# A change to a kernel

A Trainium2 kernel in Tile. Each change is traced through the code before it is run; then its result is given, and at the end why.

## The inputs

From the reference program:

~~~python
D_MODEL = 2048
BATCH = 1
SEQ = 256
DEPTH = 2
N_A_LAYERS = DEPTH // 2
N_B_LAYERS = DEPTH - N_A_LAYERS
NORM_EPS = 1e-6
RWKV_HEAD_SIZE = 64
RWKV_HEADS = D_MODEL // RWKV_HEAD_SIZE
DECAY_LORA = 96
AAA_LORA = 96
MV_LORA = 64
GN_EPS = 64e-5
NSA_HEADS = 16
NSA_GROUPS = 4
NSA_REP = NSA_HEADS // NSA_GROUPS
NSA_HEAD_DIM = D_MODEL // NSA_HEADS
NSA_WIDTH = NSA_HEADS * NSA_HEAD_DIM
KV_WIDTH = NSA_GROUPS * NSA_HEAD_DIM
N_BRANCH = 3
CMP_BLOCK = 32
CMP_STRIDE = 16
CMP_HIDDEN = 256
SEL_BLOCK = 64
SEL_TOP_N = 16
WINDOW = 512
Q_BLOCK = 64
ROPE_DIM = NSA_HEAD_DIM // 4
ROPE_THETA = 500000.0
NEG_INF = -1e30
FORCE_BONUS = 1e4
kernel_name = 'hybrid_rwkv7_nsa_yoco'
_drawn_inputs = setup_inputs
def setup_inputs(seed: int = 0) -> dict:
    key = jax.random.key(seed)
    ks = jax.random.split(key, 32)
    D = D_MODEL
    na, nb = N_A_LAYERS, N_B_LAYERS
    nv = max(na - 1, 0)
    nrm = lambda i, shape, s: jax.random.normal(ks[i], shape, jnp.float32) * s
    return {
        'x': nrm(0, (BATCH, SEQ, D), 1.0),
        'a_norm_g': 1.0 + nrm(1, (na, D), 0.02),
        'a_mu': jax.random.uniform(ks[2], (na, 6, D), jnp.float32),
        'a_w_rkvz': nrm(3, (na, 4, D, D), D ** -0.5),
        'a_w0': jax.random.uniform(ks[4], (na, D), jnp.float32, minval=-6.0, maxval=0.0),
        'a_w1': nrm(5, (na, D, DECAY_LORA), D ** -0.5),
        'a_w2': nrm(6, (na, DECAY_LORA, D), 0.1 * DECAY_LORA ** -0.5),
        'a_a0': nrm(7, (na, D), 0.1),
        'a_a1': nrm(8, (na, D, AAA_LORA), D ** -0.5),
        'a_a2': nrm(9, (na, AAA_LORA, D), 0.1 * AAA_LORA ** -0.5),
        'a_v0': nrm(10, (nv, D), 0.1),
        'a_v1': nrm(11, (nv, D, MV_LORA), D ** -0.5),
        'a_v2': nrm(12, (nv, MV_LORA, D), 0.1 * MV_LORA ** -0.5),
        'a_k_k': 0.85 + nrm(13, (na, D), 0.02),
        'a_k_a': 1.0 + nrm(14, (na, D), 0.02),
        'a_r_k': nrm(15, (na, RWKV_HEADS, RWKV_HEAD_SIZE), 0.1),
        'a_ln_g': 1.0 + nrm(16, (na, D), 0.02),
        'a_ln_b': nrm(17, (na, D), 0.02),
        'a_w_o': nrm(18, (na, D, D), D ** -0.5),
        'kv_norm_g': 1.0 + nrm(19, (D,), 0.02),
        'kv_w': nrm(20, (D, 6 * KV_WIDTH), D ** -0.5),
        'cmp_pe': nrm(21, (2, CMP_BLOCK, NSA_HEAD_DIM), 0.1),
        'cmp_w1': nrm(22, (2, CMP_BLOCK * NSA_HEAD_DIM, CMP_HIDDEN), (CMP_BLOCK * NSA_HEAD_DIM) ** -0.5),
        'cmp_w2': nrm(23, (2, CMP_HIDDEN, NSA_HEAD_DIM), CMP_HIDDEN ** -0.5),
        'b_norm_g': 1.0 + nrm(24, (nb, D), 0.02),
        'b_w_in': nrm(25, (nb, D, 2 * NSA_WIDTH + N_BRANCH * NSA_HEADS), D ** -0.5),
        'b_gate_b': nrm(26, (nb, N_BRANCH * NSA_HEADS), 0.1),
        'b_w_o': nrm(27, (nb, NSA_WIDTH, D), NSA_WIDTH ** -0.5),
        'final_g': 1.0 + nrm(28, (D,), 0.02),
    }
def setup_inputs(seed=0):
    import zlib
    import numpy as np
    out = dict(_drawn_inputs(seed))
    spreads = {}
    factors = {'a_norm_g': 2.949,
     'a_w1': 8.0,
     'a_w2': 8.0,
     'a_a0': 2.905,
     'a_a1': 3.117,
     'a_a2': 3.094,
     'a_k_k': 8.0,
     'a_k_a': 5.961,
     'a_ln_g': 6.762,
     'a_ln_b': 6.572,
     'kv_norm_g': 8.0,
     'cmp_pe': 3.892,
     'b_norm_g': 8.0,
     'b_gate_b': 8.0,
     'final_g': 2.738}
    for name, (base, spread) in spreads.items():
        noise = np.random.default_rng([zlib.crc32(name.encode()), seed]).standard_normal(out[name].shape)
        drawn = base * np.exp(spread * noise) if base else spread * noise
        out[name] = jnp.asarray(drawn.astype(out[name].dtype))
    for name, factor in factors.items():
        out[name] = (out[name] * factor).astype(out[name].dtype)
    return out
~~~

## The kernel

This version passes the check below. Parts that the changes do not touch are left out, as marked.

~~~python
import math
from contextlib import ExitStack
import numpy as np
import concourse.bass as bass
import concourse.tile as tile
from concourse import mybir
from concourse._compat import with_exitstack
F32 = mybir.dt.float32
F32R = mybir.dt.float32r
AF = mybir.ActivationFunctionType
OP = mybir.AluOpType
AX = mybir.AxisListType
PSUM = bass.MemoryType.PSUM
T, D, NK = 256, 2048, 16
LORA = 96
CH = 64
NCH = T // CH
DECAY = math.exp(-0.5)
NEG = -1e30
NCMP = 15
# ... lines 21 to 24 left out
def _layout():
# ... lines 26 to 28 left out
    f["ident"] = np.eye(128)
# ... lines 30 to 53 left out
        parts.append(v)
        off += v.shape[1]
    return cols, np.ascontiguousarray(np.concatenate(parts, 1))
COLS, BLOB = _layout()
RAWB, AHEAD, SPLB = 5, 3, 2
HS, HSK = 300, 4
W1D, CXG = 5, 1
# ... lines 61 to 67 stand in the diff
PACES, PACE, HOLD = (0.0, 1.8, 0.9, 0.9), [0.0], [False]
FILL = (3, 4, 4, 0, 0, 5, 4, 0, 4, 0, 4, 4)
FILLO, LASTFILL = 4, 36
QZ = (0, 25, 24, 1, 2, 23, 22, 21, 3, 20, 19, 18, 4, 17, 16, 15, 14, 13, 12, 11, 10)
SQG, XPG, W2G = 0, 1, 0
ZB = 8
KS, KD = 3, 3
# ... lines 75 to 78 left out
AB = dict(PF=(3,4))
# ... lines 80 to 83 left out
PRI = dict(chPE=0, chE=100, srPE=0, srE=0, skPE=0, skE=0, stE=0, atPE=1000, atE=0, cpPE=0, w=0, mx=0)
# ... lines 85 to 89 left out
    def add(self, gen):
        self.bg.append([gen, self.t, None])
# ... lines 92 to 125 left out
class Weights:
# ... lines 127 to 134 left out
    def add(self, ap, per, queue=True):
        n, cols = ap.shape[1:]
        self.pieces.append((ap, per))
        p = len(self.pieces) - 1
        units = [(p, u) for u in range(n // per)]
        if queue:
            self.queue(units)
        return units
# ... lines 143 to 157 left out
    def get(self):
        self.ensure(self.taken + self.ahead + 1)
        self.taken += 1
        return self.hl.pop(0)
    def low(self, n=99):
        while self.due and n:
            n -= 1
            lv, src, hv, eng = self.due.pop(0)
            eng.tensor_tensor(lv, src, hv.bitcast(F32), op=OP.subtract)
    def ensure(self, n):
        while self.split < min(n, len(self.order)):
# ... lines 169 to 174 left out
            src = self.raw[p][0][:, u * per:(u + 1) * per, :]
# ... lines 176 to 178 left out
            eng = self.nc.gpsimd if self.split in self.on_pool else self.nc.vector
            self.nc.scalar.activation(hv, src, AF.Copy)
            self.due.append((lv, src, hv, eng))
# ... lines 182 to 189 left out
def hybrid_kernel(ctx: ExitStack, tc: tile.TileContext, a: dict, out: bass.AP):
    nc = tc.nc
    V, S, G, PE = nc.vector, nc.scalar, nc.gpsimd, nc.tensor
    sch = Sched()
    class Ranked:
        def __init__(self, engine, key):
            self.engine, self.offset = engine, PRI[key]
        def __getattr__(self, name):
# ... lines 198 to 200 left out
            def call(*args, **kw):
                with tc.high_priority(offset=self.offset):
                    return fn(*args, **kw)
# ... lines 204 to 207 left out
    dram = ctx.enter_context(tc.tile_pool(name="dram", bufs=1, space=bass.MemoryType.DRAM))
    role, turn = {}, {}
    def banks(**kw):
        role.update(kw)
        for n in kw:
# ... lines 213 to 216 left out
            pool.tile([128, 512 if kind == "bank" else 1024], F32, name=f"{kind}{n}", bufs=1)
        return pool
    psum = open_psum([("bank", n) for n in range(8)])
    pair_tile = lambda n: psum.tile([128, 1024], F32, name=f"pair{n}", bufs=1)
    def accp(name="acc"):
        n = turn.get(name, 0)
# ... lines 223 to 226 left out
    vd = dram.tile([NK, 128, T], F32, name="vd")
    zd = dram.tile([NK, 128, T], F32, name="zd")
    def store_heads(d, nb, tt, t, eng):
        for i in range(2):
            dst = bass.AP(tensor=d.tensor, offset=d.offset + 4 * nb * 128 * T + (2 * tt + i) * CH,
                          ap=[[T, 64], [64 * T, 8], [1, 64]])
            eng.dma_start(dst, t[64 * i:64 * i + 64, :].rearrange("p (n d) -> p n d", d=64))
    W = Weights(tc, wpool, RAWB, AHEAD)
    W.raw_pool = rawp
    win = a["b_w_in"][0]
    wr, wk, wv, wz = [a["a_w_rkvz"][0, i] for i in range(4)]
    def by_rows(w, k0, nk, c0, cols):
        return w[k0 * 128:(k0 + nk) * 128, c0:c0 + cols].rearrange("(k p) c -> p k c", p=128)
    def rows(w, c0, cols, queue=True):
        return [u for k in range(0, NK, 2) for u in W.add(by_rows(w, k, 2, c0, cols), 1, queue)]
    def cols128(w, c0):
        for q in range(2):
            W.add(by_rows(w, 8 * q, 8, c0, 128), 4)
    for q in range(4):
        for k in (4 * q, 4 * q + 2):
            first, second = [W.add(wv[(k + i) * 128:(k + i + 1) * 128, 0:1024].rearrange("p (u c) -> p u c", u=2), 1, False)
                             for i in range(2)]
            third = W.add(by_rows(wv, k, 2, 1024, 512), 1, False)
            W.queue(first + third + second)
        for w1 in (a["a_w1"][0], a["a_a1"][0]):
            W.add(by_rows(w1, 4 * q, 4, 0, LORA), 4)
    rows(wv, 1536, 512)
    ZK = [("z", 0)] + [("k", j) for j in range(8)] + [("z", 1)] + [("k", j) for j in range(8, 12)] + [("z", 2)] \
        + [("k", j) for j in range(12, 16)] + [("z", 3)]
    for nm, i in ZK:
        if nm == "z":
# ... lines 258 to 265 stand in the diff
    for n, side in enumerate("LR"):
        ow[side] = [u for k in range(0, NK, 4) for u in W.add(by_rows(a["a_w_o"][0], k, 4, 256 * n, 256), 2, False)]
    for nb, k0, k1 in OSEQ + ((3, 0, 16),):
        W.queue(ow[nb][k0 // 2:k1 // 2] if nb in ("L", "R") else ow[nb][k0:k1])
    kvw = a["kv_w"]
    w1_upto = lambda k: max(0, (k - W1D) * NK // (NK - W1D))
    QB0 = [13, 9, 6, 3, 0, 16]
    for j in range(2):
        rows(kvw, 512 * j, 512)
        w1 = [u for q in range(8) for u in W.add(by_rows(a["cmp_w1"][j], 4 * q, 4, 0, HID), 2, False)]
        for k, u in enumerate(rows(kvw, 1024 + 1024 * j, 512, False)):
# ... lines 277 to 279 left out
    for ph in QZ:
        if ph < 10:
            c0 = 128 * QB0[ph]
            rows(win, c0, 128 * QB0[ph - 1] - c0 if ph else 2096 - c0)
        else:
            cols128(win, 2096 + 128 * (ph - 10))
    if APOOL:
        W.on_pool.update(range(len(W.order) - 9 * 16, len(W.order), APOOL))
    for u in range(NK - 2, -1, -2):
        W.queue(W.add(by_rows(a["b_w_o"][0], u, 2, 0, 512), 1, False)[::-1])
    for n in range(1, 3):
        rows(a["b_w_o"][0], 512 * n, 512)
    for k in range(0, NK, 4):
        W.add(by_rows(a["b_w_o"][0], k, 4, 1536, 256), 2)
    W.kept_from = len(W.order)
    for k in range(0, NK, 4):
        W.add(by_rows(a["b_w_o"][0], k, 4, 1792, 256), 2)
# ... lines 297 to 300 left out
    xn = ph1.tile([128, NK, T + 1], F32, name="xn")
    xx = ph1.tile([128, NK, T], F32, name="xx")
# ... lines 303 to 307 left out
    def load_x(tt, c0, c1):
        nc.sync.dma_start(xt[:, tt, c0:c1], a["x"][0, tt * 128:(tt + 1) * 128, c0:c1])
# ... lines 310 to 319 left out
    ident = C("ident")
# ... lines 321 to 340 left out
    def square(tt, c0, c1, i, eng):
        sl = xt[:, tt, c0:c1]
        if eng is S:
            S.activation(sq[:, :c1 - c0], sl, AF.Square, accum_out=ss[:, tt, i:i + 1])
        else:
            V.scalar_tensor_tensor(sqv[:, :c1 - c0], sl, 1.0, sl, op0=OP.mult, op1=OP.mult, accum_out=ss[:, tt, i:i + 1])
# ... lines 347 to 361 left out
            h = mixp.tile([128, T], F32R, name="mh", bufs=NK)
            l = mixp.tile([128, T], F32R, name="ml", bufs=NK)
# ... lines 364 to 371 left out
        V.tensor_tensor(l, src, h.bitcast(F32), op=OP.subtract)
# ... lines 373 to 380 left out
    def turn_x(kp):
        px = accp("tp")
# ... lines 383 to 389 left out
    def keep_warm(n, src=None):
# ... lines 391 to 396 left out
    def scale(tt, c0, c1):
# ... lines 398 to 401 left out
        S.activation(sl, sl, AF.Copy, scale=rs[:, tt, 1:2])
# ... lines 403 to 429 left out
        W.hold = True
# ... lines 431 to 465 left out
        W.hold = False
    def prep(kp):
        if kp == 2:
            banks(tp=(6,))
        px = turned_x[kp] if kp < 2 else turn_x(kp)
# ... lines 471 to 522 left out
    N256, N512 = 109.0, 216.0
    def need(key):
        if key not in mixed:
            sch.require(lambda: key in mixed)
        return mixed[key]
    def rows_step(ps, nm, k, w, ncols, ends=(0, NK - 1), tts=(0, 1)):
        wh, wl = w
        mh, ml = need((nm, k))
# ... lines 531 to 538 left out
    def rows_block(ps, nm, ncols, down=False, last=False):
# ... lines 540 to 544 left out
    def cols_step(o, nm, q, first=True, **kw):
        wh, wl = W.get()
        for s in range(4):
            k = 4 * q + s
            mh, ml = need((nm, k))
# ... lines 550 to 553 left out
    def cols_block(nm, o):
        for q in range(4):
            yield from cols_step(o, nm, q)
# ... lines 557 to 605 left out
    late = tc.alloc_tile_pool(name="late", bufs=1, side="right")
# ... lines 607 to 620 left out
    def stage_k(j):
        PE, V, S, G = Ranked(nc.tensor, "skPE"), Ranked(nc.vector, "skE"), Ranked(nc.scalar, "skE"), Ranked(nc.gpsimd, "skE")
# ... lines 623 to 629 left out
        at = sp[:, SPW - 256:]
# ... lines 631 to 640 left out
        S.activation(sqk, pk, AF.Square, scale=KK[:, j:j + 1])
# ... lines 642 to 653 left out
        S.activation(thw, thw, AF.Copy, scale=0.5, bias=0.5)
# ... lines 655 to 666 left out
        S.activation(pinv, cum, AF.Exp, scale=DECAY)
        an, f = tmp("an"), tmp("f")
        S.activation(an, tha, AF.Copy, scale=-0.5, bias=-0.5)
        S.activation(f, tha, AF.Identity, scale=KAH[:, j:j + 1], bias=KAM[:, j:j + 1])
        V.tensor_tensor(f, ksb, f, op=OP.mult)
# ... lines 672 to 675 left out
        V.tensor_tensor(an, nk, an, op=OP.mult)
        S.activation(kr, f, AF.Copy, scale=RK[:, j:j + 1])
# ... lines 678 to 694 left out
        for odd in range(2):
            for q in range(2):
# ... lines 697 to 700 left out
                src = blocks[r0:r0 + 32].rearrange("p n (e s) -> p (n e) s", e=2) if q else blocks[r0:r0 + 32, :, 0:32]
# ... lines 702 to 712 left out
    def stage_t(b):
        PE, V, S, G = Ranked(nc.tensor, "stE"), Ranked(nc.vector, "stE"), Ranked(nc.scalar, "stE"), Ranked(nc.gpsimd, "stE")
# ... lines 715 to 719 left out
        X = late.tile([128, 1024], F32, name="invX", bufs=1)
# ... lines 721 to 735 left out
        def view(t, r0, c0, n, step, rows, colsn, tr=False):
            base = t[:, r0, c0:c0 + 1]
            ap = [list(base.ap[0]), [step * 33, n], [32, rows], [1, colsn]]
            return bass.AP(tensor=base.tensor, offset=base.offset, ap=ap)
# ... lines 740 to 777 left out
        for lv in (8, 16):
# ... lines 779 to 784 left out
            for g, o in enumerate(corner):
                for j0 in range(0, lv, w):
                    yield from dot(Mt[:, j0:j0 + w, :].rearrange("p j i -> p i j"), A[:, o + lv:o + 2 * lv, o + j0:o + lv],
                                   Tt[:, g * lv + j0:g * lv + j0 + w, j0:lv], lv, w, lv - j0)
                for i0 in range(0, lv, w):
                    yield from dot(Tm[:, o + lv + i0:o + lv + i0 + w, o:o + lv],
# ... lines 791 to 802 left out
    R = [slice(0, 64), slice(64, 128)]
    H = lambda x, h: R[h ^ x]
    NU = NK // 2
    Yb, SPL0 = [], []
    inverse = lambda d, u, q: bass.AP(tensor=d.tensor, offset=d.offset + (q * 64 + u // 2 * 8 + u % 2) * 1024,
                                      ap=[[32, 32], [2048, NCH], [1, 32]])
    slot = lambda c: c % 2 * 2 + c // 2
    def load_a(U, which="AT"):
        sch.require(lambda: "T" not in which or U // 4 in tdone)
        for x in range(2):
            for h in range(2):
                j, at = 2 * U + x, 64 * (h ^ x) + 32
                if "A" in which:
                    d = abdd[j // 8][1]
                    src = bass.AP(tensor=d.tensor, offset=d.offset + (j % 8 * 8 + h) * 2048, ap=[[32, 32], [4096, NCH], [1, 32]])
                    G.dma_start(A10[at:at + 32, x, :, 0:32], src)
                if "T" in which:
                    G.dma_start(T00[64 * h:64 * h + 32, x, :, 0:32], inverse(tnd[U // 4], (j % 8) * 2 + h, 0))
    def load_y(U, eng=G, qs=(1, 0)):
        sch.require(lambda: U // 4 in tdone)
        for q in qs:
            for x in range(2):
                for h in range(2):
                    at = 64 * (h ^ x) + 32 * q
                    eng.dma_start(Yb[U % 2][at:at + 32, x, :, 32 * q:32 * q + 32],
                                inverse(yvd[U // 4], ((2 * U + x) % 8) * 2 + h, q))
    def phase_z3():
        nonlocal A10, T00, vt, zt
        ps = two()
        for k in range(NK):
            yield from rows_step(ps, "z", k, W.get(), 512)
            used.add(("z", k))
            if k == ZHOOK:
                sch.require(lambda: len(a1done) == 16)
                kph.release()
                early = tc.alloc_tile_pool(name="early", bufs=1, side="right", reuse_waits="tile")
                early_pool.append(early)
                one = lambda name, shape: early.tile(shape, F32, name=name)
                SPL0.extend(one(f"spl0{x}", [128, SPW + 256]) for x in range(2))
                A10 = one("a10", [128, 2, NCH, 64])
                Yb.append(one("Yb0", [128, 2, NCH, 64]))
                T00, vt, zt = [one(n, [128, 2, NCH, 64]) for n in ("t00", "vt", "zt")]
                for t in (Yb[0], A10, T00):
                    G.memset(t, 0.0)
        for tt in range(2):
            th = (vt, zt)[tt].rearrange("p x c d -> p (x c d)")
            S.activation(th, ps[tt], AF.Tanh, scale=0.5)
            S.activation(th, th, AF.Copy, scale=0.5, bias=0.5)
# ... lines 851 to 856 left out
    for nm, i in ZK:
        sch.run((phase_z3() if i == 3 else phase_z(i)) if nm == "z" else phase_k(i))
    phase_done.update(("z", "k"))
    sch.require(lambda: "mixed" in phase_done and len(a1done) == 16)
    ph1.release()
    scan = tc.alloc_tile_pool(name="scan", bufs=1, reuse_waits="tile")
    psum.release()
    psum = open_psum((("bank", 0), ("bank", 1), ("pair", 2), ("pair", 0), ("pair", 1)))
    banks(acc=(0, 1))
    rps = [accp() for _ in range(2)]
# ... lines 867 to 873 stand in the diff
    BKT = [[one(f"bkt{i}{x}", [128, NCH - 1, 2, 64]) for x in range(2)] for i in range(2)]
    mb = one("mb", [128, 2, T])
    ones2 = one("ones2", [128, 2])
    PCH, PBK, OU, GY, GS, AT, XS, STA, SST, NRM = [{} for _ in range(10)]
    mm = dict(stop=True, skip_group_check=True)
    each = [(x, h) for x in range(2) for h in range(2)]
    in_order = ExitStack()
    in_order.enter_context(tc.manual_schedule(engines={e.engine for e in (PE, V, S, G, nc.sync)}))
    SPLIT = (0, 256, 512, 772, 1028, SPW)
    def load_spl(U, pieces=range(10)):
        if len(pieces) == 10:
            for x in range(2):
                nc.sync.dma_start(SPL[U % 2][x][:, :SPW], spd[2 * U + x])
            return
        for i in pieces:
            x, c0, c1 = i // 5, SPLIT[i % 5], SPLIT[i % 5 + 1]
            nc.sync.dma_start(SPL[U % 2][x][:, c0:c1], spd[2 * U + x][:, c0:c1])
# ... lines 891 to 897 stand in the diff
            for i, v in enumerate((a["a_ln_g"][0], a["a_ln_b"][0])):
                src = bass.AP(tensor=v.tensor, offset=v.offset + U * 256 + x * 128 + h * 64, ap=[[0, 64], [256, nu], [1, 64]])
                nc.sync.dma_start(gb[H(x, h), i, x:2 * nu:2], src)
    def load_rows(t, d, U):
        flat = t.rearrange("p x c d -> p x (c d)")
        nc.sync.dma_start(flat[:, 0], d[2 * U])
        for h in range(2):
            nc.sync.dma_start(flat[H(1, h), 1], d[2 * U + 1, R[h]])
    def parts(U, x):
        t = SPL[U % 2][x]
        return (t[:, 0:512].rearrange("p (c x t) -> p c x t", c=NCH, x=2),
                t[:, 512:512 + NCH * (CH + 1)].rearrange("p (c t) -> p c t", c=NCH),
                t[:, SPW - 512:SPW - 256],
                t[:, SPW - 256:].rearrange("p (x c t) -> p x c t", x=2, c=NCH))
    def scale_r(U, x):
# ... lines 913 to 919 stand in the diff
        G.tensor_tensor(ARS[U % 2][x], ar[:, :, 1:, :],
                        pp[:, None, 0:NCH - 1, CH:CH + 1].to_broadcast([128, 2, NCH - 1, CH]), op=OP.mult)
    def prep(step, U):
        if step == "G":
            GY[U] = pair_tile(2).rearrange("p (x c) -> p x c", x=2)
            gp = GY[U][:, :, 0:128].rearrange("p x (c t) -> p x c t", c=NCH)
            for c in range(NCH):
                for x, h in each:
                    PE.matmul(gp[R[h], x, c, :], A10[H(x, h), x, c, :], Yb[U % 2][H(x, h), x, c, 32:64], start=True, **mm)
            gs = scan.tile([128, 2, NCH, 32], F32, name="gs", bufs=1)
# ... lines 930 to 932 left out
        elif step == "Y":
            yp = GY[U][:, :, 128:256].rearrange("p x (c t) -> p x c t", c=NCH)
            for c in range(NCH):
                for x, h in each:
                    PE.matmul(yp[H(x, h), x, c, :], T00[R[h], x, c, :], GS[U][R[h], x, c, :], start=True, **mm)
            for h in range(2):
                lo = slice(64 * h, 64 * h + 32)
                S.activation(Yb[U % 2][lo, :, :, 32:64], yp[lo], AF.Copy)
            sch.t += 550
# ... lines 942 to 948 stand in the diff
            sch.t += 300
# ... lines 950 to 956 stand in the diff
                o = x * 256 + c * 64
                for e in range(2):
                    for h in range(2):
                        k = h ^ e
                        PE.matmul(both[R[k], h * 512 + o:h * 512 + o + 64], BK[R[h], c, k, :], ar[R[h], 1, c, :], start=True, **mm)
                for h in range(2):
                    PE.matmul(m[R[h], o:o + 64], BK[R[h], c, h, :], ar[R[h], 0, c, :], start=True, **mm)
            sch.t += 900
        else:
            both, m = AT[U]
            i = int(step[1])
            out, src, mask = ((AMR[U % 2][:, i], both[:, 512 * i:512 * i + 512], "mi") if i < 2 else (AMA[U % 2], m, "mst"))
            V.tensor_tensor(out.rearrange("p x c t -> p (x c) t"), src.rearrange("p (n t) -> p n t", t=64),
                            C(mask)[:, None, :].to_broadcast([128, 2 * NCH, 64]), op=OP.mult)
    def view(U, c0, n):
        return PBK[U].rearrange("p (x c) -> p x c", x=2)[:, :, c0:c0 + n]
# ... lines 973 to 991 stand in the diff
            X = scan.tile([128, 2, 64], F32, name="X", bufs=2)
            S.activation(X, px, AF.Copy)
            XS[U] = X
            sch.t += 350
        elif p == 1:
# ... lines 997 to 1010 stand in the diff
                else:
                    V.tensor_tensor(nxt, SST[U][1], pS, op=OP.add)
                dec = None
                if c < NCH - 2:
                    dec = scan.tile([128, 2, 64], F32, name="sP", bufs=2)
                    for x in range(2):
                        S.activation(dec[:, x], nxt[:, x], AF.Copy, scale=PCH[U][:, x, c:c + 1])
                SST[U] = (nxt, dec)
            sch.t += 700
# ... lines 1020 to 1044 stand in the diff
        elif step == "v":
            (V if U == NU - 1 else G).tensor_tensor(vt[:, xs], vt[:, xs], bon[:, xs, :, None].to_broadcast([128, xs.stop - xs.start, NCH, 64]), op=OP.mult)
        elif step == "b":
            (V if U == NU - 1 else G).tensor_tensor(vt[:, xs], vt[:, xs], wide(1), op=OP.add)
        elif step == "g":
            V.tensor_tensor(O[:, xs], O[:, xs], wide(0), op=OP.mult)
        elif step == "+":
            V.tensor_tensor(O[:, xs], O[:, xs], vt[:, xs], op=OP.add)
        elif step == "z":
            V.tensor_tensor(O[:, xs], O[:, xs], zt[:, xs], op=OP.mult)
# ... lines 1055 to 1067 stand in the diff
            mixed[("y", 2 * U + x)] = (yh, yl)
        for x, (yh, yl) in enumerate(made):
            V.tensor_tensor(yl, yt[x], yh.bitcast(F32), op=OP.subtract)
        sch.t += 350
    ops = {}
    def half_step(o, k, wh, wl):
        mh, ml = need(("y", k))
        for tt in range(2):
            ts = slice(tt * 128, tt * 128 + 128)
            oo = o[:, tt * 256:tt * 256 + 256]
            kw = dict(skip_group_check=True)
            PE.matmul(oo, mh[:, ts], wh, start=k == 0 and tt == 0, stop=False, **kw)
            PE.matmul(oo, mh[:, ts], wl, start=False, stop=False, **kw)
            PE.matmul(oo, ml[:, ts], wh, start=False, stop=k == NK - 1, **kw)
            yield 3 * N256
    def o_part(nb, k0, k1):
        if nb not in ops:
            if nb in (1, 2):
                both = pair_tile(4 - 2 * nb)
# ... lines 1087 to 1091 left out
        if nb in ("L", "R"):
            for k in range(k0, k1, 2):
                wh, wl = W.get()
                for i in range(2):
                    yield from half_step(ops[nb], k + i, wh[:, i, :], wl[:, i, :])
            if nb == "R" and 0 not in ops:
                ops[0] = [[ops[s][:, tt * 256:tt * 256 + 256] for s in "LR"] for tt in range(2)]
# ... lines 1099 to 1107 stand in the diff
            yield from o_part(nb, k0, k1)
    dense = stream()
    budget = [0.0]
    def fill(n):
        budget[0] += 3 * N256 * n
        while budget[0] > 1.0:
            c = next(dense)
# ... lines 1115 to 1117 left out
    W.late = True
# ... lines 1119 to 1123 left out
    phase_done.add("scan")
# ... lines 1125 to 1128 left out
    G.memset(ones2, 1.0)
# ... lines 1130 to 1134 left out
    PBK[1] = pair_tile(1)
    for step in PROLOGUE:
        if isinstance(step, int):
            fill(step)
        elif step[0] == "V":
            PACE[0] = 0.0
            for _ in range(int(step[1:])):
                sch.pump()
        elif step[0] == "R":
            scale_r(0, int(step[1]))
        elif step == "I":
            phase_done.add("inv")
            PACE[0] = PACES[0]
        else:
            prep(step, 0)
            if step == "Y":
                load_a(1)
    for U in range(NU):
        PBK[U] = pair_tile(U % 2)
        P = U - 1
        PACE[0] = PACES[min(U + 1, 3)]
# ... lines 1156 to 1168 stand in the diff
                if U + 1 < NU:
                    load_v(U + 1)
            if U == 0 and v == 2:
                PACE[0] = 0.0
                for _ in range(9):
                    sch.pump()
# ... lines 1175 to 1193 stand in the diff
            if v > 7 and U == 0:
                load_gb(0, 6, each[v - 8:v - 7])
            if v == 10 and U in (2, 3, 4, 5):
                load_gb(6, 2, each[U - 2:U - 1])
            if v == 5 and U + 2 < NU:
                load_a(U + 2, "AT" if U != 2 else "A")
            if v == 8 and U == 2:
                load_a(U + 2, "T")
            if v == 8:
                load_rows(vt, vd, U)
            if v == 9:
                load_rows(zt, zd, U)
            fill(FILLO if U + 1 == NU else FILLL[v] if U + 2 == NU else FILL[v])
            sch.pump()
    U = NU - 1
    fill(6)
    finish(U, "nmr")
    halves = [slice(x, x + 1) for x in range(2)]
    for x in range(2):
        finish(U, ("04", "48")[x])
        for step in "vbg+z":
            if step == "g":
                fill(4)
            finish(U, step, halves[x])
# ... lines 1218 to 1223 left out
    W.late = False
# ... lines 1225 to 1227 left out
    def open_kv():
        nonlocal bp, kvp, xlp, ssh, rsh
        scan.release()
# ... lines 1231 to 1239 left out
    def rstd(ss, rs, tt):
        V.tensor_reduce(rs[:, tt, 0:1], ss[:, tt, :], axis=AX.X, op=OP.add)
        V.tensor_scalar(rs[:, tt, 0:1], rs[:, tt, 0:1], 1.0 / D, 1e-6, op0=OP.mult, op1=OP.add)
        G.tensor_tensor(rs[:, tt, 1:2], rs[:, tt, 0:1], half[:, 0:1], op=OP.pow)
    def residual(nb, ps):
        xl = xlp.tile([128, 2, 512], F32, name="xl", bufs=3)
        nc.sync.dma_start(xl, a["x"][0][:, nb * 512:(nb + 1) * 512].rearrange("(a p) c -> p a c", p=128))
        for tt in range(2):
            pieces = ps[tt] if isinstance(ps[tt], list) else [ps[tt]]
            n = 512 // len(pieces)
            for i, piece in enumerate(pieces):
# ... lines 1251 to 1256 left out
    def turn_h(nb, xl):
        for kp in range(2):
            pt = accp("tp")
            for i in range(2):
                for tt in range(2):
                    PE.transpose(pt[:, i * 256 + tt * 128:i * 256 + tt * 128 + 128],
                                 xl[:, tt, (2 * kp + i) * 128:(2 * kp + i + 1) * 128], ident)
            sch.t += 430
            for i in range(2):
                k = nb * 4 + 2 * kp + i
                src = pt[:, i * 256:i * 256 + 256]
                for nm, gg in (("kv", KVG), ("u", BG)):
                    if nm == "u":
                        h, l = ring(nm, k)
                    else:
                        h = kvp.tile([128, T], F32R, name="kvh", bufs=NK)
                        l = kvp.tile([128, T], F32R, name="kvl", bufs=NK)
                    S.activation(h, src, AF.Copy, scale=gg[:, k:k + 1])
                    V.scalar_tensor_tensor(l, src, gg[:, k:k + 1], h.bitcast(F32), op0=OP.mult, op1=OP.subtract)
# ... lines 1276 to 1298 left out
    def rope(t, g, cos, sin, pool, eng, bufs=2):
# ... lines 1300 to 1304 left out
        eng.tensor_tensor(w[0], x1, cb, op=OP.mult)
        eng.tensor_tensor(w[1], x2, sb, op=OP.mult)
        eng.tensor_tensor(w[2], x2, cb, op=OP.mult)
        eng.tensor_tensor(w[3], x1, sb, op=OP.mult)
        eng.tensor_tensor(x1, w[0], w[1], op=OP.subtract)
        eng.tensor_tensor(x2, w[2], w[3], op=OP.add)
# ... lines 1311 to 1328 left out
    def kv_c(j, t):
        CXE = G if CXG else V
        hl = [kvp.tile([128, 16, 2, GRP, NCMP], F32R, name=f"cx{v}", bufs=1) for v in range(2)]
        for gp in range(2):
# ... lines 1333 to 1336 left out
            for v in range(2):
                tmp = kvp.tile([128, 16, 2, NCMP], F32, name="cxt", bufs=2)
                src = pt.rearrange("p (g c i) -> p i g c", g=2, i=16)[:, :, :, v:v + NCMP]
# ... lines 1340 to 1346 left out
    def phase_kv(n, j=None):
        ps = two()
        o = None if j is None else accp("cmp")[:120, :HID]
        for k in range(NK):
            yield from rows_step(ps, "kv", k, W.get(), 512)
            for m in range(w1_upto(k), w1_upto(k + 1)) if j is not None else ():
                wh, wl = W.get()
# ... lines 1354 to 1368 left out
        PE, V, S, G = Ranked(nc.tensor, "cpPE"), Ranked(nc.vector, "cpPE"), Ranked(nc.scalar, "cpPE"), Ranked(nc.gpsimd, "cpPE")
# ... lines 1370 to 1380 left out
        S.activation(th, hs, AF.Tanh, scale=0.5)
        V.tensor_scalar(th, th, 0.5, 0.5, op0=OP.mult, op1=OP.add)
        V.tensor_tensor(hs, hs, th, op=OP.mult)
# ... lines 1384 to 1418 left out
    at = tc.alloc_tile_pool(name="attn", bufs=1)
# ... lines 1420 to 1426 left out
    pr = accp("PT")
# ... lines 1428 to 1465 left out
    def phase_z(h):
        o = accp("acc")
        for q in range(4):
            wh, wl = W.get()
            for s in range(4):
                k = 4 * q + s
                mh, ml = need(("u", k))
# ... lines 1473 to 1480 left out
        V.tensor_tensor(z, z, RST, op=OP.mult)
        S.activation(th, z, AF.Tanh, scale=0.5)
        V.scalar_tensor_tensor(z, th, 1.0, z, op0=OP.add, op1=OP.mult)
# ... lines 1484 to 1493 left out
    def weigh(h):
        PE, V, S, G = Ranked(nc.tensor, "atPE"), Ranked(nc.vector, "atE"), Ranked(nc.scalar, "atE"), Ranked(nc.gpsimd, "atE")
# ... lines 1496 to 1517 left out
        V.tensor_tensor(vA, vA, cb, op=OP.add)
# ... lines 1519 to 1521 left out
        V.tensor_tensor(vD, vD, cb, op=OP.add)
# ... lines 1523 to 1527 left out
        c0 = 64 * (h % 2)
# ... lines 1529 to 1533 left out
        for x in range(2):
            S.activation(P1[:, x].rearrange("p (s t) -> p s t", s=2), vB[:, x], AF.Exp,
                         bias=mx[:, 1, x:x + 1], accum_out=sm[:, 1, x:x + 1])
# ... lines 1537 to 1549 left out
    def attend(p):
        PE, V, S, G = Ranked(nc.tensor, "atPE"), Ranked(nc.vector, "atE"), Ranked(nc.scalar, "atE"), Ranked(nc.gpsimd, "atE")
# ... lines 1552 to 1554 left out
        P = []
# ... lines 1556 to 1642 left out
        V.tensor_tensor(hv, ps, hv, op=OP.add)
# ... lines 1644 to 1646 left out
    def finish(tt):
        V.tensor_reduce(rsh[:, tt, 0:1], ssf[:, tt, :], axis=AX.X, op=OP.add)
        G.tensor_tensor(rsh[:, tt, 1:2], rsh[:, tt, 0:1], half[:, 0:1], op=OP.pow)
        for i, (c0, c1) in enumerate(((0, 256), (256, 512), (512, 1024), (1536, 2048), (1024, 1536))):
            hv = h2[:, tt, c0:c1] if i != 3 else h3[:, tt, :]
            if i in (1, 3):
                S.activation(hv, hv, AF.Copy, scale=RS[tt])
            else:
                V.tensor_scalar(hv, hv, RS[tt], None, op0=OP.mult)
            (nc.scalar if i == 3 else nc.sync).dma_start(out[0, tt * 128:(tt + 1) * 128, c0:c1], hv)
    def phase_bo():
# ... lines 1658 to 1666 left out
        for m in range(8):
            wh, wl = W.get()
# ... lines 1669 to 1674 left out
        for tt in range(2):
            o = ps[tt][:, :256]
            ts = slice(tt * 128, tt * 128 + 128)
            for k in range(NK):
                wh, wl = [w[:, k % 2, :] for w in kept[k // 2]]
                mh, ml = mixed[("ob", k)]
# ... lines 1681 to 1709 left out
~~~

## The check

Each version is built for the chip and then run in the instruction-level simulator with its race detector on. The run must end, and the outputs must be finite and agree with the reference within bounds. A version can fail by a data race, a semaphore race, a deadlock, NaN or inf, wrong values, a read of memory that it has not written, or a refusal by the build. The simulator fills memory that was never written with NaN and refuses most reads of bytes that still belong to an earlier tile. Tile gives a tile its slot at its first write; tiles of one tag take their slots in the order in which the code first writes them, while other ready work may be reordered; a deadlock over slots is found when the kernel is built. The race detector takes semaphore waits and drains, with what follows from them, as order. Queue order serves between TensorE's matmuls and transposes, except in the row-tile case below; on another engine it does not order a compute instruction's write after an earlier compute instruction's read, whatever the distance. It also counts as data races, when nothing orders them, two engines on one PSUM bank and 32-partition quadrant, reads included; two matmuls from different row tiles of one tiling mode into one bank and quadrant; and two Pool instructions in which different Q7 cores both read or both write the same 16 partitions, the cores being counted from each operand's start partition. A wait on an engine's compute instruction covers its earlier compute instructions. Most reads of SBUF or PSUM bytes last written under another tensor's name are refused, padding included.

## Change 1, to the kernel above

~~~diff
--- before.py
+++ after.py
@@ -61,7 +61,7 @@
 KPO = 3
 KLAG = 2
 AUX = {2: ("B0",), 3: ("G",), 4: ("B1", "Y"), 7: ("A0",), 9: ("A1",), 10: ("T", "M2"), 11: ("M0", "M1")}
-NORM = {1: ("nmr", "02"), 4: ("v", "b", "24"), 5: ("46",), 6: ("68",), 7: ("g",), 8: ("+", "z")}
+NORM = {0: ("s0", "s1"), 1: ("s2", "s3", "rg"), 2: ("v",), 3: ("b",), 4: ("nmr",), 5: ("02", "24"), 6: ("46",), 7: ("68",), 8: ("g", "+", "z")}
 FILLL = (3, 4, 4, 0, 0, 5, 4, 0, 4, 0, 4, 4)
 PROLOGUE = ("R0", "R1", 6, "G", "B0", 4, "I", "Y", "B1", 2, "A0", 2, "A1", "M2", "M0", "M1", "V5", 2)
 ZHOOK = 9
@@ -258,8 +258,9 @@
             rows(wz, 512 * i, 512)
         else:
             cols128(wk, 128 * i)
-    for j in range(NK):
-        cols128(wr, 128 * j)
+    for u in range(NK // 2):
+        for q in range(4):
+            W.add(by_rows(wr, 4 * q, 4, 256 * u, 256), 2)
     OSEQ = (("L", 0, 10), ("L", 10, 12), ("R", 0, 12), (1, 0, 12), ("L", 12, 14), ("R", 12, 14), (1, 12, 14), (2, 0, 14),
             ("L", 14, 16), ("R", 14, 16), (1, 14, 16), (2, 14, 16))
     ow = {nb: rows(a["a_w_o"][0], 512 * nb, 512, False) for nb in range(1, 4)}
@@ -867,7 +868,7 @@
     one = lambda name, shape: scan.tile(shape, F32, name=name)
     SPL = [SPL0, [one(f"spl1{x}", [128, SPW + 256]) for x in range(2)]]
     Yb.append(one("Yb1", [128, 2, NCH, 64]))
-    UV = [one(f"uv{i}", [128, 2, NCH, 2, 64]) for i in range(2)]
+    UV = [one(f"uv{i}", [128, 2, 2, NCH, 64]) for i in range(2)]
     AMA = [one(f"ama{i}", [128, 2, NCH, 64]) for i in range(2)]
     AMR = [one(f"amr{i}", [128, 2, 2, NCH, 64]) for i in range(2)]
     ARS = [[one(f"ars{i}{x}", [128, 2, NCH - 1, 64]) for x in range(2)] for i in range(2)]
@@ -891,7 +892,7 @@
     def load_v(U, eng=nc.sync):
         for x in range(2):
             for h in range(2):
-                eng.dma_start(UV[U % 2][R[h], 1 - x, :, h, :], vd[2 * U + x, R[h], :].rearrange("p (c d) -> p c d", c=NCH))
+                eng.dma_start(UV[U % 2][R[h], 1 - x, h], vd[2 * U + x, R[h], :].rearrange("p (c d) -> p c d", c=NCH))
     gb = one("gb", [128, 2, 12, 64])
     def load_gb(U, nu, part):
         for x, h in part:
@@ -913,7 +914,7 @@
         if x == 0:
             PCH[U] = scan.tile([128, 2, NCH], F32, name="pc", bufs=3)
         BK, pp, kr, ar = parts(U, x)
-        pr = rps[x][:, 0:256]
+        pr = rps[U % 2][:, 256 * x:256 * x + 256]
         V.tensor_tensor(ar[:, 1], c3(pr), pp[:, :, 1:], op=OP.mult)
         V.tensor_tensor(mb[:, x], pr, kr, op=OP.mult)
         G.tensor_copy(PCH[U][:, x], pp[:, :, CH])
@@ -942,7 +943,7 @@
         elif step[0] == "B":
             x = int(step[1])
             BK = parts(U, x)[0]
-            bt = rps[0] if U else PBK[1][:, 512 * x:512 * x + 512]
+            bt = rps[1 - U % 2] if U else PBK[1][:, 512 * x:512 * x + 512]
             for c in range(NCH - 1):
                 PE.transpose(bt[:, c * 128:c * 128 + 128], BK[:, c].rearrange("p x t -> p (x t)"), ident)
             S.activation(BKT[U % 2][x], bt[:, :384].rearrange("p (c h k) -> p c h k", c=NCH - 1, h=2), AF.Copy)
@@ -950,7 +951,7 @@
         elif step[0] == "A":
             x = int(step[1])
             if x == 0:
-                AT[U] = (pair_tile(2), rps[1])
+                AT[U] = (pair_tile(2), rps[U % 2])
             both, m = AT[U]
             BK, pp, kr, ar = parts(U, x)
             for c in range(NCH):
@@ -973,19 +974,19 @@
     def removal(U, c):
         uv, px = UV[U % 2], view(U, 0, 64)
         for x, h in each:
-            PE.matmul(px[H(x, h), x], AMA[U % 2][R[h], x, c, :], uv[R[h], 1 - x, c, h, :], start=True, **mm)
+            PE.matmul(px[H(x, h), x], AMA[U % 2][R[h], x, c, :], uv[R[h], 1 - x, h, c, :], start=True, **mm)
     def phase(U, c, p):
         uv, px, pu, pS = UV[U % 2], view(U, 0, 64), view(U, 64, 64), view(U, 128, 64)
         O = view(U, 192 + 64 * c, 64)
         st = SST[U][0] if c else None
         if p == 0:
-            removal(U, c)
             if c == 0:
                 for i in range(NCH):
                     for x, h in each:
                         o = x * 512 + 448 + 2 * i
-                        PE.matmul(PBK[U][H(x, h), o:o + 2], mb[R[h], x, 64 * i:64 * i + 64], ones2[R[h]], start=False, **mm)
-            else:
+                        PE.matmul(PBK[U][H(x, h), o:o + 2], mb[R[h], x, 64 * i:64 * i + 64], ones2[R[h]], start=True, **mm)
+            removal(U, c)
+            if c:
                 for k, o in enumerate((px, O)):
                     for x, h in each:
                         PE.matmul(o[H(x, h), x], ARS[U % 2][x][R[h], k, c - 1, :], st[R[h], x, :], start=False, **mm)
@@ -997,14 +998,14 @@
             for x, h in each:
                 PE.matmul(pu[R[1 - h], 1 - x], Yb[U % 2][H(x, h), x, slot(c), :], XS[U][H(x, h), x, :], start=False, **mm)
             for h in range(2):
-                S.activation(uv[R[1 - h], :, c, h, :], pu[R[1 - h]], AF.Copy)
+                S.activation(uv[R[1 - h], :, h, c, :], pu[R[1 - h]], AF.Copy)
             sch.t += 200
         else:
             for x, h in each:
-                PE.matmul(O[H(x, h), x], AMR[U % 2][:, h, x, c, :], uv[:, 1 - x, c, h, :], start=False, **mm)
+                PE.matmul(O[H(x, h), x], AMR[U % 2][:, h, x, c, :], uv[:, 1 - x, h, c, :], start=False, **mm)
             if c < NCH - 1:
                 for x, h in each:
-                    PE.matmul(pS[R[h], x], BKT[U % 2][x][:, c, h, :], uv[:, 1 - x, c, h, :], start=False, **mm)
+                    PE.matmul(pS[R[h], x], BKT[U % 2][x][:, c, h, :], uv[:, 1 - x, h, c, :], start=False, **mm)
                 nxt = scan.tile([128, 2, 64], F32, name="S", bufs=3)
                 if c == 0:
                     V.tensor_copy(nxt, pS)
@@ -1020,25 +1021,34 @@
     def stats(U, c):
         if c == 0:
             STA[U] = (scan.tile([128, 2, 4, 6], F32, name="sta", bufs=2), scan.tile([128, 2, 4, 2], F32, name="mv", bufs=2))
-        sta = STA[U][0]
+        src = view(U, 192 + 64 * c, 64) if U == NU - 1 else OU[U][:, :, 64 * c:64 * c + 64]
         for x in range(2):
-            V.bn_stats(sta[:, x, c, :], view(U, 192 + 64 * c, 64)[:, x])
+            V.bn_stats(STA[U][0][:, x, c, :], src[:, x])
     def finish(U, step, xs=slice(0, 2)):
+        if step == "copy":
+            OU[U] = scan.tile([128, 2, 264], F32, name="O", bufs=1)
+            whole = PBK[U].rearrange("p (x c) -> p x c", x=2)[:, :, 192:456]
+            if U == NU - 1:
+                S.activation(OU[U][:, :, 256:264], whole[:, :, 256:264], AF.Copy)
+            else:
+                S.activation(OU[U], whole, AF.Copy)
+            return
+        if step[0] == "s":
+            stats(U, int(step[1]))
+            return
         sta, mv = STA[U]
         if step == "rg":
             rg = scan.tile([128, 2, 4], F32, name="rg", bufs=2)
-            NRM[U] = (rg, scan.tile([128, 2, 4], F32, name="nmr", bufs=2), scan.tile([128, 2, 4], F32, name="bon", bufs=2))
-            OU[U] = scan.tile([128, 2, NCH, 64], F32, name="O", bufs=1)
+            NRM[U] = (rg, scan.tile([128, 2, 4], F32, name="nmr", bufs=2))
             V.tensor_tensor(mv, sta[:, :, :, 1:3], sta[:, :, :, 4:6], op=OP.add)
             V.tensor_tensor(rg, sta[:, :, :, 1], sta[:, :, :, 4], op=OP.subtract)
             V.scalar_tensor_tensor(rg, rg, 16.0, rg, op0=OP.mult, op1=OP.mult)
             V.tensor_tensor(rg, rg, mv[:, :, :, 1], op=OP.add)
             V.tensor_scalar(rg, rg, 1.0 / 64.0, 64e-5, op0=OP.mult, op1=OP.add)
             G.tensor_tensor(rg, rg, half[:, 0:8].rearrange("p (a b) -> p a b", a=2), op=OP.pow)
-            S.activation(NRM[U][2], view(U, 448, 8)[:, :, 0:8:2], AF.Copy)
             return
-        rg, nmr, bon = NRM[U]
-        O = OU[U]
+        rg, nmr = NRM[U]
+        O, bon = OU[U][:, :, 0:256].rearrange("p x (c d) -> p x c d", c=NCH), OU[U][:, :, 256:264:2]
         wide = lambda i: gb[:, i, 2 * (U % 6) + xs.start:2 * (U % 6) + xs.stop, None, :].to_broadcast([128, xs.stop - xs.start, NCH, 64])
         if step == "nmr":
             V.scalar_tensor_tensor(nmr, mv[:, :, :, 0], -0.5, rg, op0=OP.mult, op1=OP.mult)
@@ -1055,13 +1065,13 @@
         else:
             for n in range(int(step[0]), int(step[1])):
                 x, i = n // 4, n % 4
-                S.activation(O[:, x, i, :], view(U, 192 + 64 * i, 64)[:, x], AF.Identity, scale=rg[:, x, i:i + 1], bias=nmr[:, x, i:i + 1])
+                S.activation(O[:, x, i, :], view(U, 192 + 64 * i, 64)[:, x] if U == NU - 1 else O[:, x, i, :], AF.Identity, scale=rg[:, x, i:i + 1], bias=nmr[:, x, i:i + 1])
     def turn_y(U):
         yt = [PBK[U][:, x * 512:x * 512 + 256] for x in range(2)]
         for i in range(NCH):
             for x, h in each:
                 r = H(x, h)
-                PE.matmul(yt[x][R[h], i * 64:i * 64 + 64], OU[U][r, x, i, :], ident[r, r], start=True, **mm)
+                PE.matmul(yt[x][R[h], i * 64:i * 64 + 64], OU[U][r, x, 64 * i:64 * i + 64], ident[r, r], start=True, **mm)
         made = [ring("y", 2 * U + x) for x in range(2)]
         for x, (yh, yl) in enumerate(made):
             S.activation(yh, yt[x], AF.Copy)
@@ -1099,9 +1109,22 @@
             return
         for k in range(k0, k1):
             yield from rows_step(ops[nb], "y", k, W.get(), 512)
+    def pair_block(nm, o):
+        kw = dict(skip_group_check=True)
+        for k0 in range(0, NK, 2):
+            wh, wl = W.get()
+            for i in range(2):
+                k = k0 + i
+                mh, ml = need((nm, k))
+                for x in range(2):
+                    oo, c = o[:, 256 * x:256 * x + 256], slice(128 * x, 128 * x + 128)
+                    PE.matmul(oo, wh[:, i, c], mh, start=k == 0 and x == 0, stop=False, **kw)
+                    PE.matmul(oo, wh[:, i, c], ml, start=False, stop=False, **kw)
+                    PE.matmul(oo, wl[:, i, c], mh, start=False, stop=k == NK - 1, **kw)
+                    yield 3 * N256
     def stream():
-        for j in range(NK):
-            yield from cols_block("r", rps[j % 2][:, 0:256])
+        for u in range(NU):
+            yield from pair_block("r", rps[u % 2])
         phase_done.add("r")
         banks(acc=(0, 1))
         for nb, k0, k1 in OSEQ:
@@ -1156,13 +1179,15 @@
         for v in range(12):
             HOLD[0] = U > 0 and v in (0, 1, 2, 11)
             phase(U, v // 3, v % 3)
-            if v % 3 == 2:
+            if v % 3 == 2 and U == NU - 1:
                 stats(U, v // 3)
             sch.pump()
             if v == 10 and U + 2 < NU:
                 load_y(U + 2, qs=(1,))
             if v == 11:
-                finish(U, "rg")
+                finish(U, "copy")
+                if U == NU - 1:
+                    finish(U, "rg")
             if v == 0:
                 if U and U + 1 < NU:
                     load_y(U + 1, qs=(0,))
@@ -1175,19 +1200,18 @@
                 PACE[0] = PACES[1]
             if v < 10 and U + 2 < NU:
                 load_spl(U + 2, (v,))
-            if v == 1 and U + 1 < NU:
+            if v == 6 and U + 1 < NU:
                 scale_r(U + 1, 0)
-            if v == 6 and U + 1 < NU:
                 scale_r(U + 1, 1)
-            if U:
-                for step in NORM.get(v, ()):
-                    finish(P, step)
             for step in AUX.get(v, ()):
                 if step == "T":
                     if U:
                         turn_y(P)
                 elif U + 1 < NU:
                     prep(step, U + 1)
+            if U:
+                for step in NORM.get(v, ()):
+                    finish(P, step)
             if v == 3 and U == 0:
                 for tt in range(2):
                     store_heads(zd, 3, tt, z3[tt], G)
~~~

### Trace

1. The hunks in order.
- `NORM`: new steps `s0`..`s3`, `rg` at v=0,1; `v`,`b` at 2,3; `g`,`+`,`z` at 8.
- `wr` queued as 256-column pieces, 2 k-rows per unit.
- `UV` dims swapped to `[128,2,2,NCH,64]`; `load_v` follows.
- `scale_r` reads `rps[U % 2]`, columns `256*x`.
- `bt` becomes `rps[1 - U % 2]`; `m` becomes `rps[U % 2]`.
- `removal`, `phase`: new `uv` indices; the bonus matmuls move ahead of `removal` with `start=True`.
- `stats`, `finish`, `turn_y`: tile `O` is `[128,2,264]`, filled by step `copy`; tag `bon` goes.
- `pair_block` replaces `cols_block("r", ...)` in `stream`.
- Main loop: `copy` at v=11, both `scale_r` at v=6, `NORM` after `AUX`.

2. Weights. Each `W.add(by_rows(wr, 4*q, 4, 256*u, 256), 2)` gives 2 units; 4 pieces give 8 units of k 0-1, ..., 14-15. `pair_block` takes 8 `W.get()` with `k0` 0, 2, ..., 14. The total is 8×8 = 64, as the old 16×4. A unit is 2×256 elements, as for the `"L"`/`"R"` pieces. The order matches.

3. Flags in `pair_block`. `start=k == 0 and x == 0` clears the bits of the whole bank on all four quadrants; x=1 at k=0 finds columns 256:512 clear and overwrites. The Trainium skill, "PSUM — Partial Sum Buffer", gives this idiom for groups on disjoint columns, and warns that a second `first_mm` in the same bank and quadrant makes the open group overwrite its partial sum without an error. That warning governs steps 4 and 5.

4. When is each r group open? `fill(n)` adds `3*N256*n` to the budget and each yield is `3*N256`, so `fill(n)` advances about n yields; the lines that subtract are left out. A pair takes 16×2 = 32 yields. `FILL` sums to 3+4+4+0+0+5+4+0+4+0+4+4 = 32. `PROLOGUE` fills 6+4+2+2+2 = 16. Its first entries `R0`, `R1` need pair 0 complete, so left-out lines 1115-1134 advance 32 yields; their exact count is not printed. The old code confirms the phase: 16 prologue yields finished old block 2 before `scale_r(1, 0)` at v=1, and 3+4+4+5 = 16 finished block 3 before v=6.
In the new stream, trip U starts with pair U+1 half done in `rps[(U+1) % 2]`. Fills of v=0,1,2,5 finish it before `scale_r(U + 1, 0)` and `(U + 1, 1)` at v=6. The fills of v=6,8,10,11 (16 yields) open pair U+2 in `rps[U % 2]`.

5. Do other writers land in an open bank? U=0: `prep("B0", 1)` at v=2 and `B1` at v=4 use `rps[1 - 1] = rps[0]`. Pair 0 was read in the prologue, `m` of `AT[0]` = `rps[0]` was read by `M2` there, and pair 2 opens after v=6. The bank is free. `A0`/`A1` for U+1=1 at v=7, 9 write `rps[1]` after both `scale_r` at v=6; `M2` reads at v=10; pair 3 opens at v=6 of trip 1. Trip 3: `B` for 4 uses `rps[1]`, pair 4 runs in `rps[0]` until v=5, `A` for 4 writes `rps[0]`, pair 5 opens in `rps[1]` after v=6. In the prologue, `A0` for U=0 writes `rps[0]` after `R0`, `R1`, while pair 1 fills `rps[1]`. Trip 6: pair 7 ends at v=5 (`FILLL` 3+4+4+5 = 16) in `rps[1]`, `B` for 7 uses `rps[0]`. From v=6 `o_part("L", ...)` runs while `m` of `AT[7]` sits in `rps[1]` until v=10; the old code had the same bank and timing for `m`, but which bank `"L"` takes stands in left-out lines 1087-1091. The next `accp()` after `banks(acc=(0, 1))` in `stream` is bank 0, last read by `B1` at v=4.

6. `B0`, `B1` for U+1 need `BK` only, not the r product. `A0` at v=7 needs `ar[:, 1]` for x=0, written at v=6. Did moving `scale_r(U + 1, 0)` from v=1 clash over `mb`? `phase(U, 0, 0)` reads `mb` at v=0, before the write at v=6. `load_spl(U + 2, (v,))` writes `SPL[U % 2]`, the other buffer.

7. Bits in `PBK[U]`. Each bonus matmul with `start=True` writes 2 columns once and clears bits only; the data of the earlier `i` stays. Rows `H(x, h)`, bank x. `removal` then clears both halves of both banks again, so `pu`, `O`, `pS` with `start=False` overwrite first. At c>0, `removal` clears, `px` adds, `O` overwrites and p=2 adds. Row tiles: for fixed x, h=0 and h=1 write partitions `R[h ^ x]`, different quadrants. For a fixed bank and half the row tile is `R[h]` in both the bonus and `removal`, so no new cross-tile pair arises.

8. Tile `O`, `bufs=1`. `copy` at v=11 of trip U writes columns 0:264 from PSUM 192:456: four chunks 192:448 and bonus 448:456, all written. The previous `O` is last read by `turn_y(P)` at v=10, so the slot frees before the write. For U=7 only 256:264 is copied; steps `04`, `48` write 0:256 from PSUM before `g`, and `bon` = 256:264:2 reads written columns. The left-out tail 1218-1223 must call `turn_y`, which reads 0:256.

9. Tags `sta`, `mv`, `rg`, `nmr`, `bufs=2`. Trip U calls `s0`..`s3` for P, then `rg`, `nmr` at v=4, `02`..`68` at v=5-7, `g` at 8, `turn_y` at 10. Statistics are read from `O` before the in-place activation. Trip 7: `STA[6]` is made at v=0, `STA[7]` at v=2; `STA[5]` finished in trip 6. `mv` of 6 is written at v=1, of 7 at v=11. `NRM[6]` and `NRM[7]` take two slots. No slot cycle forms. `finish(U, "rg")` for U=7 follows `stats(7, 3)` in the same v=11.

10. `vt`, `zt`, `gb`. `v` at v=2 reads `vt` loaded at v=8 of the trip before. At v=8 `finish(P, "+")` is traced before `load_rows(vt, vd, U)`; `z` precedes the `zt` load at v=9. `load_gb(6, 2, ...)` at v=10 of trips 2-5 overwrites entries 0:4, last read for P=1 at v=8 of trip 2. `load_gb(0, 6)` ends at v=11 of trip 0, before `b` at v=3 of trip 1.

11. `UV`: every access uses `[.., 1-x, h, c, :]`; the ScalarE write `uv[R[1 - h], :, h, c, :]` is `[64,2,64]` like `pu`. `load_v` fills rows `R[h]`, the copy fills `R[1-h]`. Operands: `bn_stats` on SBUF and GpSimd's `bon` in SBUF are legal; the in-place activation covers identical bytes. SBUF grows by 64 bytes for `O` and loses the `bon` tag.

12. No fault follows from the printed lines. The riskiest access is the read of `rps[U % 2]` in `scale_r` at v=6, which holds only if pair U+1 ends in the fill of v=5; the 16+16 count of `PROLOGUE` and `FILL` closes it, and `bt = rps[1 - U % 2]` keeps the transposes out of the open group. The residual risk is the unprinted initial fill and the bank of `"L"`. The forecast is a pass.

Verdict before the run: it passes the check (chance of passing: 72 in 100).

### Result

The version passed the check. It also gave the right result on a Trainium2 chip.

## Why change 1 passed

A near version failed with a data race:

~~~text
PsumBankConflict: PSUM bank conflict (core 0): PE WRITE(pair0_5093) and the earlier PE WRITE(pair0_5093) both use PSUM bank 5, partitions 64-95, and nothing orders them: the earlier instruction is PE instruction #2147 and engine PE is only synchronized with PE instructions through #2076. PSUM collision: two Tensor Engine matmuls from different row tiles (stationary operands at SBUF partitions 64 and 0, tiling mode 64x64) write the same PSUM bank quadrant (partitions 64-127 and 64-127) without ordering. The PE array runs different row tiles of one tiling mode concurrently; on trn2 this is NRT error 1004 (PSUM_COLLISION) at 4 or more fp32 columns per matmul and silently wrong sums at 1-2 colum [cut]
~~~

From that version to this one (the hunks that bear on the fault; 17 others are left out):

~~~diff
--- before.py
+++ after.py
@@ -969,34 +970,26 @@
             V.tensor_tensor(out.rearrange("p x c t -> p (x c) t"), src.rearrange("p (n t) -> p n t", t=64),
                             C(mask)[:, None, :].to_broadcast([128, 2 * NCH, 64]), op=OP.mult)
-    def view_o(U, c):
-        return PBK[U][:, 0:512].rearrange("p (x c) -> p x c", x=2)[:, :, 64 * c:64 * c + 64]
     def view(U, c0, n):
-        return PBK[U][:, 512:896].rearrange("p (x c) -> p x c", x=2)[:, :, c0:c0 + n]
-    def sums(U):
-        for i in range(NCH):
-            for x, h in each:
-                o = 896 + 8 * x + 2 * i
-                PE.matmul(PBK[U][H(x, h), o:o + 2], mb[R[h], x, 64 * i:64 * i + 64], ones2[R[h]], start=True, **mm)
-        sch.t += 300
+        return PBK[U].rearrange("p (x c) -> p x c", x=2)[:, :, c0:c0 + n]
     def removal(U, c):
         uv, px = UV[U % 2], view(U, 0, 64)
         for x, h in each:
-            PE.matmul(px[H(x, h), x], AMA[U % 2][R[h], x, c, :], uv[R[h], 1 - x, c, h, :], start=x == 0, **mm)
+            PE.matmul(px[H(x, h), x], AMA[U % 2][R[h], x, c, :], uv[R[h], 1 - x, h, c, :], start=True, **mm)
     def phase(U, c, p):
         uv, px, pu, pS = UV[U % 2], view(U, 0, 64), view(U, 64, 64), view(U, 128, 64)
-        O = view_o(U, c)
+        O = view(U, 192 + 64 * c, 64)
         st = SST[U][0] if c else None
         if p == 0:
             if c == 0:
-                sums(U)
+                for i in range(NCH):
+                    for x, h in each:
+                        o = x * 512 + 448 + 2 * i
+                        PE.matmul(PBK[U][H(x, h), o:o + 2], mb[R[h], x, 64 * i:64 * i + 64], ones2[R[h]], start=True, **mm)
             removal(U, c)
             if c:
-                for x, h in each:
-                    PE.matmul(px[H(x, h), x], ARS[U % 2][x][R[h], 0, c - 1, :], st[R[h], x, :], start=False, **mm)
+                for k, o in enumerate((px, O)):
+                    for x, h in each:
+                        PE.matmul(o[H(x, h), x], ARS[U % 2][x][R[h], k, c - 1, :], st[R[h], x, :], start=False, **mm)
             X = scan.tile([128, 2, 64], F32, name="X", bufs=2)
-            S.activation(X, px, AF.Copy)
-            if c:
-                for x, h in each:
-                    PE.matmul(O[H(x, h), x], ARS[U % 2][x][R[h], 1, c - 1, :], st[R[h], x, :], start=x == 0, **mm)
             S.activation(X, px, AF.Copy)
             XS[U] = X
~~~

The layout of `PBK[U]` decides it. The Trainium skill, "PSUM — Partial Sum Buffer", states the rule and the message agrees: matmuls from different row tiles of one tiling mode must not write one bank and quadrant unordered.

The bonus matmuls take the stationary `mb[R[h], ...]` and write partitions `H(x, h)` = `R[h ^ x]`. So (x,h) = (0,1) and (1,0) both write partitions 64-127, from row tiles 64 and 0. The line `o = x * 512 + 448 + 2 * i` puts them in different banks. `view` does the same for `removal`, because it splits the whole pair by x. Each bank half then has a single 64-row tile.

The near version's `sums` used `o = 896 + 8 * x + 2 * i`, columns 896:912, so both x shared the second bank. In the order of `open_psum`, `pair0` is banks 4 and 5. That matches "bank 5" and "partitions 64 and 0". The pair is likely (0,1) then (1,0) in `sums` at U=0. The message does not name it, and the near `removal`, through `PBK[U][:, 512:896]`, has the same clash but is issued later. At 2 columns per matmul, the message and the skill page both expect silently wrong sums on a chip (not run).

The trace in hindsight. Step 7 decided it: "For a fixed bank and half the row tile is `R[h]`". It did not quote `x * 512` as the closing line, and step 12 ranked the `rps[U % 2]` read as riskier than the row tiles.

The counts hold: 64 weight units, `FILL` 32, `PROLOGUE` 16, 64 bytes more for `O`.

Three steps rested on left-out lines: step 4 (the initial 32 yields and the budget subtraction), step 5 (the next `accp()` is bank 0, a guess) and step 8 (`turn_y` in the tail). The pass and the chip run show no fault there, but they do not show which bank `"L"` takes.

To carry over. When small 64-row matmuls are moved or repacked in a PSUM tile, list the stationary start partition, output partitions and bank for each loop index. Check that no bank and quadrant receives two row tiles of one tiling mode without a wait or an explicit drain between them.
